# A change to a kernel

A Trainium2 kernel in Tile. Each change is traced through the code before it is run; then its result is given, and at the end why.

## The inputs

From the reference program:

~~~python
D_MODEL = 1024
BATCH = 1
SEQ = 512
DEPTH = 2
N_A_LAYERS = DEPTH // 2
N_B_LAYERS = DEPTH - N_A_LAYERS
CONV_WIDTH = 31
N_HEADS = 16
HEAD_DIM = D_MODEL // N_HEADS
D_FF = 4 * D_MODEL
D_PLE = 256
Q_BLOCK = 128
EPS = 1e-6
NEG_BIG = -1e30
DEPTH_2 = 1
LRU_WIDTH = 512
LRU_HEADS = 8
LRU_HEAD_DIM = LRU_WIDTH // LRU_HEADS
LRU_CONV = 4
LRU_C = 8.0
MOBA_HEADS = 8
MOBA_HEAD_DIM = 64
MOBA_WIDTH = MOBA_HEADS * MOBA_HEAD_DIM
MOBA_BLOCK = 256
MOBA_TOPK = 3
MOBA_Q_CHUNK = 16
MEM_LEN = 256
XATTN_HEADS = 4
XATTN_HEAD_DIM = 128
XATTN_WIDTH = XATTN_HEADS * XATTN_HEAD_DIM
N_BRANCH = 3
IN_COLS = 2 * LRU_WIDTH + 3 * MOBA_WIDTH + XATTN_WIDTH + N_BRANCH * D_MODEL
D_FF_2 = 3 * D_MODEL
FFN_CONV = 3
NORM_EPS = 1e-6
_drawn_inputs = setup_inputs
def setup_inputs(seed=0):
    out = dict(first_inputs(seed))
    for name, value in second_inputs(seed + 1).items():
        if name != "x":
            out[name + "_2"] = value
    return out
def setup_inputs(seed=0):
    import zlib
    import numpy as np
    out = dict(_drawn_inputs(seed))
    spreads = {}
    factors = {'mix_norm': 2.74,
     'conv_b_pw1': 5.219,
     'conv_b_dw': 2.767,
     'conv_ln_b': 5.596,
     'kv_norm': 4.45,
     'ple_norm': 8.0,
     'mix_norm_gain_2': 3.655,
     'lru_b_a_2': 29.157,
     'lru_b_x_2': 8.0,
     'mem_norm_gain_2': 8.0,
     'ffn_norm_gain_2': 10.471,
     'ffn_conv_b_2': 29.439,
     'final_norm_gain_2': 22.872,
     'lru_conv_b_2': 3.156}
    for name, (base, spread) in spreads.items():
        noise = np.random.default_rng([zlib.crc32(name.encode()), seed]).standard_normal(out[name].shape)
        drawn = base * np.exp(spread * noise) if base else spread * noise
        out[name] = __import__('jax').numpy.asarray(drawn.astype(out[name].dtype))
    for name, factor in factors.items():
        out[name] = (out[name] * factor).astype(out[name].dtype)
    return out
~~~

## The kernel

This version passes the check below. Parts that the changes do not touch are left out, as marked.

~~~python
from contextlib import ExitStack
import numpy as np
import concourse.bass as bass
import concourse.tile as tile
from concourse import mybir
from concourse._compat import with_exitstack
F32 = mybir.dt.float32
F32R = mybir.dt.float32r
BF = mybir.dt.bfloat16
AF = mybir.ActivationFunctionType
ALU = mybir.AluOpType
AX = mybir.AxisListType
S = 512
D = 1024
KT = 8
EPS = 1e-6
TAPS = 31
MEM = 256
PW = 2048
NEG = -1e30
_VECS = [
    ("mix0", 8), ("mix1", 8), ("kvn", 8), ("ffn0", 8), ("ffn1", 8), ("ple0", 8), ("ple1", 8),
# ... lines 23 to 26 left out
_VOFF = {}
_n = 0
for _k, _c in _VECS:
    _VOFF[_k] = _n
    _n += _c
NV = _n
def _panel_keys():
# ... lines 34 to 46 left out
    ks += [("xa", i) for i in range(2)] + [("ga", i) for i in range(2)]
    ks += [("vm", 0), ("qk", 0), ("qk", 1)]
    for n in range(3):
        for h in range(2):
            if (n, h) == (0, 1):
                ks += [("vm", 1), ("qk", 2), ("qk", 3)]
            if (n, h) == (1, 0):
                ks += [("qx", i) for i in range(2)]
            ks += [("gl", n, 2 * h), ("br", n, h), ("gl", n, 2 * h + 1)]
    ks += [("out", i) for i in range(4)]
    for c in range(3):
        ks += [("gu", 8 * c + i) for i in range(8)] + [("dn", c, i) for i in range(4)]
    return ks
_KEYS = _panel_keys()
_PIDX = {k: i for i, k in enumerate(_KEYS)}
MM = 0.216
class Flow:
    def __init__(self):
        self.t = 0.0
        self.sides = []
        self.inside = False
    def tick(self, us):
        self.t += us
        if not self.inside:
            for s in list(self.sides):
                while not s["done"] and s["at"] <= self.t:
                    self.step(s)
    def step(self, s):
        outer, self.inside = self.inside, True
        try:
            s["at"] = max(self.t, s["at"]) + next(s["gen"])
        except StopIteration:
            s["done"] = True
            self.sides.remove(s)
        self.inside = outer
    def spawn(self, gen, delay=0.0):
        s = {"gen": gen, "at": self.t + delay, "done": False}
        self.sides.append(s)
        return s
    def finish(self, s):
        while not s["done"]:
            self.t = max(self.t, s["at"])
            self.step(s)
    def until(self, cond):
        n = 0
        while not cond():
            s = min(self.sides, key=lambda s: s["at"])
            self.t = max(self.t, s["at"])
            self.step(s)
            n += 1
            assert n < 10000
@with_exitstack
def kernel_body(ctx: ExitStack, tc, x_t, p_t, mem_t, vec, w, w_f, w_lru, rows, consts, out, upto=None):
    nc = tc.nc
    act, dve, pool, pe = nc.scalar, nc.vector, nc.gpsimd, nc.tensor
    cp = ctx.enter_context(tc.tile_pool(name="cp", bufs=1))
    wp = ctx.enter_context(tc.tile_pool(name="wp", bufs=2))
    tp = ctx.enter_context(tc.tile_pool(name="tp", bufs=NSLOT))
    sp = ctx.enter_context(tc.tile_pool(name="sp", bufs=8))
    pp = ctx.enter_context(tc.tile_pool(name="pp", bufs=2, space=bass.MemoryType.PSUM))
    dp = ctx.enter_context(tc.tile_pool(name="dp", bufs=1, space=bass.MemoryType.DRAM))
    ctx.enter_context(tc.manual_schedule())
    flow = Flow()
    tick = flow.tick
    uid = [0]
    def nm(p):
        uid[0] += 1
        return f"{p}{uid[0]}"
    def slot(dt=F32, p="t"):
        return tp.tile([128, S], dt, name=nm(p), tag="t", bufs=NSLOT)
    def mid(n, dt, p):
        return wp.tile([128, n], dt, name=nm(p), tag="mid", bufs=4)
    def bank(tag="mm", bufs=4):
        return pp.tile([128, S], F32, name=nm(tag), tag=tag, bufs=bufs)
    def small(n, p="s"):
        return sp.tile([128, n], F32, name=nm(p), tag=f"s{n}", bufs=12 if n < 8 else 2)
    dma = nc.sync.dma_start
    V = cp.tile([128, NV], F32, name="V")
    C = cp.tile([128, 257], F32, name="C")
    identb = cp.tile([128, 128], BF, name="identb")
    maskb = cp.tile([128, 128], BF, name="maskb")
    mhalf = cp.tile([128, 4], F32, name="mhalf")
    ident = C[:, 0:128]
    mean_col = C[:, 256:257]
    def col(name, f, tap=0, per=8):
        c = _VOFF[name] + tap * per + f
        return V[:, c:c + 1]
    raws, parts = {}, {}
    def load(i, pieces=1):
        if i < len(_KEYS) and i not in raws:
            r = wp.tile([128, PW], F32, name=nm("raw"), tag="raw", bufs=2)
            raws[i] = r
            c = PW // pieces
            return [lambda k=k: dma(r[:, c * k:c * k + c], w[i, :, c * k:c * k + c]) for k in range(pieces)]
        return []
    def splitting(i, pieces=4):
        hi = wp.tile([128, PW], F32R, name=nm("hi"), tag="hi", bufs=2)
        lo = wp.tile([128, PW], F32R, name=nm("lo"), tag="lo", bufs=2)
        parts[i] = (hi, lo)
        r = raws[i]
        c = PW // pieces
        for k in range(pieces):
            s = slice(c * k, c * k + c)
            act.copy(hi[:, s], r[:, s])
            (pool if LO_POOL(_KEYS[i]) else dve).tensor_sub(lo[:, s], r[:, s], hi[:, s].bitcast(F32))
            if k < pieces - 1:
                yield 1.2
    ahead = {}
    def prefetch(i, delay):
        for g in load(i) + load(i + 1):
            g()
        if i < len(_KEYS):
            ahead[i] = flow.spawn(splitting(i), delay)
    def panel(key, fetch=True):
        i = _PIDX[key]
        if i not in ahead:
            ahead[i] = flow.spawn(splitting(i))
        flow.finish(ahead[i])
        if fetch:
            prefetch(i + 1, PREFETCH)
        return parts[i]
    def mm3(ps, wh, wl, xh, xl, start, stop, cost=MM):
        pe.matmul(ps, wh, xh, start=start, stop=False)
        pe.matmul(ps, wh, xl, start=False, stop=False)
        pe.matmul(ps, wl, xh, start=False, stop=stop)
        tick(3 * cost)
    def gemm(ps, pan, c0, xs, width=256, ks=None, m=128):
        hi, lo = pan
        n = len(xs)
        for k in range(n) if ks is None else ks:
            if xs[k] is None:
                flow.until(lambda: xs[k] is not None)
            a = k * width + c0
            mm3(ps, hi[:, a:a + m], lo[:, a:a + m], xs[k][0], xs[k][1], k == 0, k == n - 1,
                MM * ps.shape[-1] / S)
    def couter(pan, xs, ks=None, banks=None):
        banks = banks or [bank(), bank()]
        for k in range(len(xs)) if ks is None else ks:
            for j in range(2):
                gemm(banks[j], pan, 128 * j, xs, ks=[k])
        return banks
    def pairs(keys, xs):
        for i, key in enumerate(keys):
            pan = panel(key)
            if i == 0:
                for j, ps in enumerate(couter(pan, xs)):
                    yield j, ps
            else:
                for j in range(2):
                    ps = bank()
                    gemm(ps, pan, 128 * j, xs)
                    yield 2 * i + j, ps
    def split(src, g=None, n=S, scale=None):
        xh, xl = slot(F32R, "xh"), slot(F32R, "xl")
        if g is None:
            act.copy(xh[:, :n], src)
            dve.tensor_sub(xl[:, :n], src, xh[:, :n].bitcast(F32))
        else:
            act.activation(xh[:, :n], src, AF.Copy, scale=g)
            dve.scalar_tensor_tensor(xl[:, :n], src, g, xh[:, :n].bitcast(F32), op0=ALU.mult, op1=ALU.subtract)
        return xh[:, :n], xl[:, :n]
    class Norm:
        def __init__(self, n=S, total=KT):
            self.ss, self.last, self.n, self.left = None, None, n, total
        def add(self, t, g=None):
            n = self.n
            self.left -= 1
            q = slot(p="sq")
            act.activation(q[:, :n], t, AF.Square, scale=1.0 if g is None else g)
            if self.ss is None:
                self.ss = q
            elif self.left == 0:
                self.last = q
            else:
                pool.tensor_add(self.ss[:, :n], self.ss[:, :n], q[:, :n])
        def mean(self):
            return fmean([self.ss, self.last], self.n)
    def fmean(tiles, n=S):
        nb = n // 128
        ps = bank("tp", 2)
        for b in range(nb):
            for i, t in enumerate(tiles):
                pe.matmul(ps[:, b:b + 1], t[:, 128 * b:128 * b + 128], mean_col, start=i == 0,
                          stop=i == len(tiles) - 1)
        tick(0.1 * nb)
        return ps[:, :nb]
    def rsqrt4(ps):
        nb = ps.shape[-1]
        v, r = small(4), small(4)
        dve.tensor_scalar(v[:, :nb], ps, EPS, None, op0=ALU.add)
        pool.tensor_tensor(r[:, :nb], v[:, :nb], mhalf[:, :nb], op=ALU.pow)
        return r
    def bcast(r4, nb=4, copy=True):
        ps = bank("tp", 2)
        for b in range(nb):
            pe.matmul(ps[:, 128 * b:128 * b + 128], r4[:, b:b + 1].to_broadcast([128, 128]), ident,
                      start=True, stop=True)
        tick(0.22 * nb)
        if not copy:
            return ps
        t = slot(p="rbc")
        act.copy(t[:, :128 * nb], ps[:, :128 * nb])
        return t
    class Front:
        def __init__(self, g=None, lag=4.0):
            self.g, self.lag = g, lag
            self.xs = [None] * KT
            self.norm = Norm()
            self.r4 = self.rbc = self.side = None
        def add(self, f, t):
            if self.g is not None:
                self.xs[f] = split(t, self.g(f))
            self.norm.add(t)
            if self.norm.left == 0:
                self.side = flow.spawn(self.chain(), self.lag)
        def chain(self):
            self.r4 = rsqrt4(self.norm.mean())
            yield 3.0
            self.rbc = bcast(self.r4)
        def get(self):
            flow.finish(self.side)
            return self.rbc
    h = []
    def done(tiles):
        for s in list(flow.sides):
            flow.finish(s)
        for f in range(KT):
            dma(out[f], tiles[f])
    dma(V, vec)
    first = load(0, 4)
    for f in range(KT):
        t = slot(p="h")
        (dma if f % 2 == 0 else nc.scalar.dma_start)(t, x_t[f])
        if f % 2 == 0:
            first[f // 2]()
        h.append(t)
    dma(C, consts)
    dve.memset(mhalf, -0.5)
    front = Front(lambda f: col("mix0", f))
    ahead[0] = flow.spawn(splitting(0, 4))
    flow.finish(ahead[0])
    for f in range(KT):
        front.add(f, h[f])
    dve.tensor_copy(identb, ident)
    dve.tensor_copy(maskb, C[:, 128:256])
    us, acc = [None] * KT, [None] * KT
    wdh, wdl = cp.tile([128, TAPS], F32R, name="wdh"), cp.tile([128, TAPS], F32R, name="wdl")
    def conv_dve(fs):
        for f in fs:
            while us[f] is None:
                yield 0.5
            u = us[f]
            a = bank("sc", 2)
            dve.tensor_scalar(a, u, col("w_dw", f, TAPS - 1), col("b_dw", f), op0=ALU.mult, op1=ALU.add)
            for j in range(TAPS - 1):
                sh = TAPS - 1 - j
                if j == TAPS - 2:
                    b = slot(p="acc")
                    act.copy(b[:, :sh], a[:, :sh])
                else:
                    b = a
                dve.scalar_tensor_tensor(b[:, sh:], u[:, :S - sh], col("w_dw", f, j), a[:, sh:],
                                         op0=ALU.mult, op1=ALU.add)
                if j % 2 == 1:
                    yield DVE_RATE[0]
            acc[f] = b
    def conv_pool(fs):
        for f in fs:
            while us[f] is None:
                yield 0.5
            u = us[f]
            a = slot(p="acc")
            act.activation(a, u, AF.Identity, scale=col("w_dw", f, TAPS - 1), bias=col("b_dw", f))
            for j in range(TAPS - 1):
                sh = TAPS - 1 - j
                t = slot(p="tap")
                act.activation(t[:, sh:], u[:, :S - sh], AF.Copy, scale=col("w_dw", f, j))
                pool.tensor_add(a[:, sh:], a[:, sh:], t[:, sh:])
                yield 1.35
            acc[f] = a
    def conv_pe(fs):
        for f in fs:
            while us[f] is None:
                yield 0.5
            uh, ul = us[f]
            s = slice(_VOFF["w_dw"] + f, _VOFF["w_dw"] + 8 * TAPS, 8)
            act.copy(wdh, V[:, s])
            dve.tensor_sub(wdl, V[:, s], wdh.bitcast(F32))
            a = slot(p="acc")
            pc = bank("tp", 2)
            def diags(j0):
                dh, dl = slot(F32R), slot(F32R)
                for j in range(j0, min(j0 + 4, TAPS)):
                    c = slice(128 * (j - j0), 128 * (j - j0) + 128)
                    act.activation(dh[:, c], ident, AF.Copy, scale=wdh[:, j:j + 1].bitcast(F32))
                    act.activation(dl[:, c], ident, AF.Copy, scale=wdl[:, j:j + 1].bitcast(F32))
                return dh, dl
            nxt = diags(0)
            yield 2.0
            for j0 in range(0, TAPS, 4):
                dh, dl = nxt
                if j0 + 4 < TAPS:
                    nxt = diags(j0 + 4)
                for j in range(j0, min(j0 + 4, TAPS)):
                    c = slice(128 * (j - j0), 128 * (j - j0) + 128)
                    mm3(pc, dh[:, c], dl[:, c], uh[:, j:j + S], ul[:, j:j + S], j == 0, j == TAPS - 1)
                yield 3.0
            act.activation(a, pc, AF.Identity, bias=col("b_dw", f))
            acc[f] = a
    convs = [flow.spawn(conv_dve(DVE_CONV)), flow.spawn(conv_pool(POOL_CONV)), flow.spawn(conv_pe(PE_CONV))]
    for f in range(KT):
        pan = panel(("pw1", f))
        pa, pg = bank(), bank()
        if f == 0:
            couter(pan, front.xs, banks=[pa, pg])
        else:
            gemm(pg, pan, 128, front.xs)
        rbc = front.get()
        ta, tg = slot(), slot()
        dve.tensor_mul(tg, pg, rbc)
        act.activation(tg, tg, AF.Sigmoid, bias=col("b_g", f))
        if f > 0:
            gemm(pa, pan, 0, front.xs)
        dve.tensor_mul(ta, pa, rbc)
        if f in PE_CONV:
            u, uh, ul = (mid(S + TAPS - 1, d, "u") for d in (F32, F32R, F32R))
            pool.memset(u[:, :TAPS - 1], 0.0)
            dve.scalar_tensor_tensor(u[:, TAPS - 1:], ta, col("b_a", f), tg, op0=ALU.add, op1=ALU.mult)
            act.copy(uh, u)
            dve.tensor_sub(ul, u, uh.bitcast(F32))
            us[f] = (uh, ul)
        else:
            u = slot(p="u")
            dve.scalar_tensor_tensor(u, ta, col("b_a", f), tg, op0=ALU.add, op1=ALU.mult)
            us[f] = u
    DVE_RATE[0] = DVE_RATE[1]
    prd = dp.tile([KT, 128, S], F32, name="prd")
    def ple_proj(l, keep):
        pan = panel(("plp", l))
        res = []
        px = []
        for k in range(2):
            t = slot(p="p")
            dma(t, p_t[l, k])
            px.append(split(t))
        for f in range(KT):
            ps = bank()
            gemm(ps, pan, 128 * f, px, width=1024)
            t = slot(p="pr")
            act.copy(t, ps)
            res.append(t)
            if not keep:
                dma(prd[f], t)
        return res
    pr = ple_proj(0, True)
    ple_proj(1, False)
    memd = dp.tile([4, 128, S], F32, name="memd")
    def mem_kv():
        mt, ms = [], []
        n = Norm(MEM)
        for f in range(KT):
            t = slot(p="mt")
            dma(t[:, :MEM], mem_t[f])
            mt.append(t)
        for f in range(KT):
            ms.append(split(mt[f][:, :MEM], col("memn", f), MEM))
            n.add(mt[f][:, :MEM])
        m4 = mbc = None
        for i in range(2):
            pan = panel(("mk", i))
            t = slot(p="mk")
            for j in range(2):
                ps = bank()
                gemm(ps[:, :MEM], pan, 128 * j, ms)
                if mbc is None:
                    m4 = rsqrt4(n.mean())
                    mbc = bcast(m4, 2)
                dve.tensor_mul(t[:, MEM * j:MEM * j + MEM], ps[:, :MEM], mbc[:, :MEM])
            dma(memd[i], t)
        vv = [slot(p="mv") for _ in range(2)]
        for i in range(2):
            pan = panel(("mv", i))
            for b in range(2):
                ps = bank()
                token_major(ps, pan, ms, b)
                act.activation(vv[b][:, 256 * i:256 * i + 256], ps[:, :256], AF.Copy, scale=m4[:, b:b + 1])
        for b in range(2):
            dma(memd[2 + b], vv[b])
    def token_major(ps, pan, xs, b):
        hi, lo = pan
        s = slice(128 * b, 128 * b + 128)
        for k in range(KT):
            c = slice(256 * k, 256 * k + 256)
            pe.matmul(ps[:, :256], xs[k][0][:, s], hi[:, c], start=k == 0, stop=False)
            pe.matmul(ps[:, :256], xs[k][0][:, s], lo[:, c], start=False, stop=False)
            pe.matmul(ps[:, :256], xs[k][1][:, s], hi[:, c], start=False, stop=k == KT - 1)
            tick(1.5 * MM)
    mem_kv()
    for s in convs:
        flow.finish(s)
    sm = slot(p="sm")
    order = list(DVE_CONV) + list(POOL_CONV) + list(PE_CONV)
    pool.tensor_add(sm, acc[0], acc[1])
    for f in range(2, KT - 1):
        pool.tensor_add(sm, sm, acc[f])
    ps = fmean([sm, acc[KT - 1]])
    m4 = small(4)
    dve.tensor_copy(m4, ps)
    mbc = bcast(m4, copy=False)
    ps = bank("tp", 2)
    sqs = []
    for f in range(KT):
        dve.tensor_sub(acc[f], acc[f], mbc)
        q = slot(p="sq")
        act.activation(q, acc[f], AF.Square)
        sqs.append(q)
    ps = fmean(sqs)
    rbc = bcast(rsqrt4(ps), copy=False)
    ys = [None] * KT
    front = Front(lambda f: col("ffn0", f))
    def ln_out():
        for f in range(KT):
            dve.tensor_mul(acc[f], acc[f], rbc)
            act.activation(acc[f], acc[f], AF.Silu, scale=col("ln_g", f), bias=col("ln_b", f))
            ys[f] = split(acc[f])
            yield 1.2
    side = flow.spawn(ln_out())
    for f, ps in pairs([("pw2", i) for i in range(4)], ys):
        dve.scalar_tensor_tensor(h[f], ps, col("b_pw2", f), h[f], op0=ALU.add, op1=ALU.add)
        front.add(f, h[f])
    if upto == "conv":
        return done(h)
    def ffn(l, front, nxt):
        for c in range(4):
            z = []
            for _, ps in pairs([("w1", l, c, i) for i in range(4)], front.xs):
                rbc = front.get()
                t = slot(p="z")
                dve.scalar_tensor_tensor(t, ps, 0.0, rbc, op0=ALU.max, op1=ALU.mult)
                act.activation(t, t, AF.Square)
                z.append(split(t))
            for f, ps in pairs([("w2", l, c, i) for i in range(4)], z):
                dve.tensor_add(h[f], ps, h[f])
                if c == 3:
                    nxt.add(f, h[f])
    def ple(l, front, pr, after):
        for f, ps in pairs([("plg", l, i) for i in range(4)], front.xs):
            rbc = front.get()
            t = slot()
            dve.tensor_mul(t, ps, rbc)
            act.activation(t, t, AF.Sigmoid)
            dve.tensor_mul(t, t, pr[f])
            dve.tensor_add(h[f], h[f], t)
            after(f)
    pf = Front(lambda f: col("ple0", f))
    ffn(0, front, pf)
    if upto == "ffn0":
        return done(h)
    front = Front(lambda f: col("mix1", f), 6.0)
    ple(0, pf, pr, lambda f: front.add(f, h[f]))
    if upto == "ple0":
        return done(h)
    def diag(t, i):
        a = t[:, 128 * i:128 * i + 128]
        return bass.AP(tensor=a.tensor, offset=a.offset, ap=[a.ap[0], [384, i + 1], [1, 128]])
    class Head:
        scale = 1.0
        def __init__(self, half, kt, qt, rows, vs, out, after, gate, vgate):
            self.half, self.kt, self.qt, self.rows, self.vs = half, kt, qt, rows, vs
            self.out, self.after, self.gate, self.vgate = out, after, gate, vgate
            self.a = slice(64 * half, 64 * half + 64)
            self.b = slice(64 - 64 * half, 128 - 64 * half)
            self.P, self.ps, self.pt = {}, {}, {}
        def steps(self, b):
# ... lines 521 to 523 left out
            for i in range(4):
                t = b + GAP * i
                yield t, lambda i=i: self.scores(i), None
                yield t + 0.4, lambda i=i: self.top(i), None
                yield t + 1.1, lambda i=i: self.exp(i), None
                yield t + 1.9, lambda i=i: self.unit(i), None
                yield t + LAG, lambda i=i: self.turn(i), None
# ... lines 531 to 539 left out
        def prep0(self):
            self.kk, self.k2, self.qq, self.q2 = (slot(F32R, p) for p in ("kk", "k2", "qq", "q2"))
            for t, r in zip((self.q2, self.k2), self.rows):
                dma(t[64:68].bitcast(F32), r.bitcast(F32))
            act.copy(self.kk[self.a], self.kt()[self.a])
            act.copy(self.qq[self.a], self.qt()[self.a])
        def prep1(self):
            a, b, kt, kk = self.a, self.b, self.kt(), self.kk
            dve.tensor_sub(self.k2[0:64], kt[a], kk[a].bitcast(F32))
            pool.tensor_scalar(kk[b], kt[a], 1.0, 0.0, op0=ALU.mult, op1=ALU.add)
        def prep2(self):
            a, b, qt, qq = self.a, self.b, self.qt(), self.qq
            dve.tensor_sub(qq[b], qt[a], qq[a].bitcast(F32))
            pool.tensor_scalar(self.q2[0:64], qt[a], 1.0, 0.0, op0=ALU.mult, op1=ALU.add)
        def keys(self, i):
            return 128 * (i + 1)
        def scores(self, i):
            n = self.keys(i)
            tb = slice(128 * i, n)
            ps = self.ps[i] = bank("sc", 2)
            pe.matmul(ps[:, :n], self.qq[:, tb], self.kk[:, :n], start=True, stop=False)
            pe.matmul(ps[:, :n], self.q2[0:68, tb], self.k2[0:68, :n], start=False, stop=False)
            pe.matmul(ps[:, tb], identb, maskb, start=False, stop=True)
            tick(2 * max(0.109, MM * n / S) + 0.056)
        def top(self, i):
            n = self.keys(i)
            self.nmx = small(1)
            dve.tensor_reduce(self.nmx, self.ps[i][:, :n], axis=AX.X, op=ALU.max, negate=True)
            if self.scale != 1.0:
                dve.tensor_scalar(self.nmx, self.nmx, self.scale, None, op0=ALU.mult)
        def exp(self, i):
            n = self.keys(i)
            P, self.l = slot(p="P"), small(1)
            act.activation(P[:, :n], self.ps.pop(i)[:, :n], AF.Exp, bias=self.nmx, scale=self.scale,
                           accum_out=self.l)
            self.P[i] = P
        def unit(self, i):
            P, rl, n = self.P[i], small(1), self.keys(i)
            dve.reciprocal(rl, self.l)
            pool.tensor_scalar(P[:, :n], P[:, :n], rl, 0.0, op0=ALU.mult, op1=ALU.add)
        def turn(self, i):
            P = self.P.pop(i)
            nb = self.keys(i) // 128
            self.pt[i] = pp.tile([128, 4, 128], F32, name=nm("ptp"), tag="tp", bufs=2)
            for j in range(nb):
                pe.transpose(self.pt[i][:, j], P[:, 128 * j:128 * j + 128], ident)
            tick(0.109 * nb)
        def part(self, t, i):
            return diag(t, i)
        def high(self, i):
            nb = self.keys(i) // 128
            if i == 0:
                self.pth, self.ptl = mid(TRI, F32R, "pth"), mid(TRI, F32R, "ptl")
            act.copy(self.part(self.pth, i), self.pt[i][:, :nb])
        def low(self, i):
            nb = self.keys(i) // 128
            dve.tensor_sub(self.part(self.ptl, i), self.pt.pop(i)[:, :nb], self.part(self.pth, i).bitcast(F32))
        def weigh(self):
            vs = self.vs()
            ps = self.po = bank()
            for j in range(4):
                c = slice(S * j, 384 * j + S)
                pe.matmul(ps[:, 128 * j:], vs[j], self.pth[:, c], start=j == 0, stop=False)
                pe.matmul(ps[:, 128 * j:], vs[j], self.ptl[:, c], start=False, stop=j == 3)
            tick(1.2)
        def out0(self):
            self.t = slot()
            act.copy(self.t[self.a], self.po[self.b])
        def out1(self):
            self.o = self.out()
            dve.tensor_add(self.o[self.a], self.po[self.a], self.t[self.a])
        def out2(self):
            self.y = slot(F32R, "yh"), slot(F32R, "yl")
            act.copy(self.y[0], self.o)
        def out3(self):
            dve.tensor_sub(self.y[1], self.o, self.y[0].bitcast(F32))
            self.after(self.y)
    class MemHead(Head):
        scale = 128 ** -0.5
        def __init__(self, hd, after):
            self.hd, self.after, self.half = hd, after, 1
            self.gate = self.vgate = None
            self.P, self.ps, self.pt = {}, {}, {}
        def keys(self, i):
            return MEM
        def prep0(self):
            self.qs = split(qx[self.hd])
        def prep1(self):
            hd = self.hd
            self.ks = split(memk[hd // 2][:, MEM * (hd % 2):MEM * (hd % 2) + MEM], None, MEM)
        def prep2(self):
            pass
        def scores(self, i):
            tb = slice(128 * i, 128 * i + 128)
            ps = self.ps[i] = bank("sc", 2)
            mm3(ps[:, :MEM], self.qs[0][:, tb], self.qs[1][:, tb], self.ks[0], self.ks[1], True, True, 0.109)
        def part(self, t, i):
            return t[:, :2 * S].rearrange("p (j c) -> p j c", j=2)[:, :, 128 * i:128 * i + 128]
        def weigh(self):
            ps = self.o = bank()
            hs = slice(128 * self.hd, 128 * self.hd + 128)
            for j in range(2):
                c = slice(S * j, S * j + S)
                mm3(ps, vsp[j][0][:, hs], vsp[j][1][:, hs], self.pth[:, c], self.ptl[:, c], j == 0, j == 1)
        def out0(self):
            pass
        def out1(self):
            pass
# ... lines 648 to 664 left out
        pan = panel(key)
# ... lines 666 to 680 left out
    def kv_splits():
        for f in range(KT):
            xkv[f] = split(h[f], col("kvn", f))
            yield 2.0
# ... lines 685 to 688 left out
    for f, ps in pairs([("q", i) for i in range(4)], front.xs):
        rbc = front.get()
        t = slot(p="q")
        dve.scalar_tensor_tensor(t, ps, 0.125, rbc, op0=ALU.mult, op1=ALU.mult)
        qraw[f] = t
        if f == 5:
# ... lines 695 to 714 left out
            fox = dp.tile([2, 16, 4, S], F32R, name="fox")
# ... lines 716 to 718 left out
    ks_, vs_, os_, ot_ = {}, {}, [None] * KT, {}
    def head(hd, kt, qt, rows, vs, ot, ys):
        p, half, g = hd // 2, hd % 2, hd // 4
        def out():
            if half == 0:
                ot[p] = slot(p="o")
            return ot[p]
        def after(y):
            ys[p] = y
            del ot[p], qt[p], kt[p]
        return Head(half, lambda: kt[p], lambda: qt[p], rows,
                    lambda: [v[:, 128 * (hd % 4):128 * (hd % 4) + 128] for v in vs[g]],
                    out, after, lambda: p in kt, lambda: g in vs)
    def fox_head(hd):
        return head(hd, ks_, qraw, (fox[0, hd], fox[1, hd]), vs_, ot_, os_)
    att = flow.spawn(attend([fox_head(i) for i in range(16)], FOX_PERIOD))
    for g in range(4):
        pan = panel(("k", g))
# ... lines 737 to 748 left out
    gemm(b2, pan1, 0, os_, ks=range(6))
    def o_evac(f, ps):
        dve.tensor_add(h[f], ps, h[f])
        nf.add(f, h[f])
# ... lines 753 to 756 left out
    gemm(b2, pan1, 0, os_, ks=(6, 7))
    o_evac(2, b2)
    flow.finish(att)
    ps = bank()
# ... lines 761 to 763 left out
        pan = panel(("o", i))
# ... lines 765 to 776 left out
    front = Front(lambda f: gg[:, f:f + 1], 6.0)
# ... lines 778 to 782 left out
    def to_second(f):
        n2.add(h[f], col("fin", f))
        front.add(f, h[f])
# ... lines 786 to 788 left out
    resid = dp.tile([KT, 128, S], F32, name="resid")
# ... lines 790 to 809 left out
    xs = front.xs
    wl = [slot(p="wl") for _ in range(2)]
# ... lines 812 to 814 left out
    def proj(key, dst):
        for f, ps in pairs([(key, i) for i in range(2)], xs):
            flow.until(lambda: "bc" in fac)
            t = slot(p=key)
            dve.tensor_mul(t, ps, fac["bc"])
            dst[f] = t
# ... lines 821 to 901 left out
    mob = dp.tile([36, S], F32R, name="mob")
    dma(mob.bitcast(F32), rr_[0:36].bitcast(F32))
    rbc, rc4 = fac["bc"], fac["r4"]
    qs_, ks_, vs_, ot_, yb = {}, {}, {}, {}, [None] * 4
    def qk(p):
        pan = panel(("qk", p))
        pq, pk = bank(), bank()
        gemm(pq, pan, 0, xs)
        qs_[p] = slot(p="q")
        dve.scalar_tensor_tensor(qs_[p], pq, 0.125, rbc, op0=ALU.mult, op1=ALU.mult)
        gemm(pk, pan, 128, xs)
        t = slot(p="k")
        dve.tensor_mul(t, pk, rbc)
        ks_[p] = t
    def moba_head(hd):
        return head(hd, ks_, qs_, (mob[32:36], mob[4 * hd:4 * hd + 4]), vs_, ot_, yb)
# ... lines 918 to 949 left out
    ms = [None] * KT
# ... lines 951 to 966 left out
    flow.finish(att)
    vsp = [split(t) for t in memv]
    yc = [None] * 4
    def mem_after(hd):
        return lambda y: yc.__setitem__(hd, y)
    att = flow.spawn(attend([MemHead(i, mem_after(i)) for i in range(4)], MEM_PERIOD))
    branch(1, 0, yb)
    branch(1, 1, yb)
    flow.finish(att)
    branch(2, 0, yc)
    branch(2, 1, yc)
    h = [slot(p="h") for _ in range(KT)]
    for f in range(KT):
        dma(h[f], resid[f])
    front = Front(lambda f: col("ffn2", f))
    for f, ps in pairs([("out", i) for i in range(4)], ms):
        dve.tensor_add(h[f], ps, h[f])
        front.add(f, h[f])
    if upto == "mix":
        return done(h)
    last = Front()
    for c in range(3):
        z = []
        for i in range(8):
            m = 8 * c + i
            pan = panel(("gu", m))
            pg, pu = bank(), bank()
            if i == 0:
                couter(pan, front.xs, banks=[pg, pu])
            else:
                gemm(pg, pan, 0, front.xs)
            rbc = front.get()
            g, t, up = slot(), slot(), slot()
            dve.tensor_mul(g, pg, rbc)
            dve.tensor_scalar(t, g, col("fcw", m, 2, 24), col("fcb", m), op0=ALU.mult, op1=ALU.add)
            for j in range(2):
                sh = 2 - j
                dve.scalar_tensor_tensor(t[:, sh:], g[:, :S - sh], col("fcw", m, j, 24), t[:, sh:],
                                         op0=ALU.mult, op1=ALU.add)
            act.activation(t, t, AF.Gelu_apprx_tanh)
            if i > 0:
                gemm(pu, pan, 128, front.xs)
            dve.tensor_mul(up, pu, rbc)
            dve.tensor_mul(t, t, up)
            z.append(split(t))
        for f, ps in pairs([("dn", c, i) for i in range(4)], z):
            dve.tensor_add(h[f], ps, h[f])
            if c == 2:
                last.add(f, h[f])
    rbc = last.get()
    for f in range(KT):
        t = slot(p="out")
        dve.scalar_tensor_tensor(t, h[f], col("fin2", f), rbc, op0=ALU.mult, op1=ALU.mult)
        (dma if f % 2 else nc.scalar.dma_start)(out[f], t)
NSLOT = 60
TRI = 1664
PREFETCH = 2.0
DVE_RATE = [2.0, 1.55]
POOL_CONV = (0, 3)
PE_CONV = (7,)
DVE_CONV = (1, 2, 4, 5, 6)
GAP = 2.0
LAG, LAG2 = 5.0, 4.0
FOX_PERIOD = 7.25
MOBA_PERIOD = 9.0
MEM_PERIOD = 9.0
LO_POOL = lambda key: key[0] in ("k", "v", "qk", "vm") or key[:2] in (("gl", 0), ("br", 0))
def _pack(inp):
    a = {k: np.asarray(v) for k, v in inp.items()}
    sq = lambda n: a[n][0]
    def wide(m, c0, n):
        k = m.shape[0] // 128
        return m[:, c0:c0 + n].reshape(k, 128, n).transpose(1, 0, 2).reshape(128, k * n)
    def two(m1, c1, m2, c2):
        k = m1.shape[0] // 128
        t = np.empty((128, k, 256), np.float32)
        t[:, :, :128] = m1[:, c1:c1 + 128].reshape(k, 128, 128).transpose(1, 0, 2)
        t[:, :, 128:] = m2[:, c2:c2 + 128].reshape(k, 128, 128).transpose(1, 0, 2)
        return t.reshape(128, k * 256)
    pw1, win = sq("conv_w_pw1"), sq("w_in_2")
    wk, wmem = a["w_kvf"], sq("w_mem_kv_2")
    def get(key):
        t = key[0]
        if t == "pw1":
            return two(pw1, 128 * key[1], pw1, D + 128 * key[1])
        if t == "plp":
            return wide(a["ple_w_proj"][key[1]], 0, 1024)
        if t == "mk":
            return wide(wmem, 256 * key[1], 256)
        if t == "mv":
            return wide(wmem, 512 + 256 * key[1], 256)
        if t == "pw2":
            return wide(sq("conv_w_pw2"), 256 * key[1], 256)
        if t == "q":
            return wide(sq("attn_w_q"), 256 * key[1], 256)
        if t == "k":
            return wide(wk, 256 * key[1], 256)
        if t == "v":
            return wide(wk, D + 256 * key[1], 256)
        if t == "o":
            return wide(sq("attn_w_o"), 256 * key[1], 256)
        if t == "w1":
            return wide(a["ffn_w1"][key[1]], 1024 * key[2] + 256 * key[3], 256)
        if t == "w2":
            return wide(a["ffn_w2"][key[1]][1024 * key[2]:1024 * key[2] + 1024], 256 * key[3], 256)
        if t == "plg":
            return wide(a["ple_w_gate"][key[1]], 256 * key[2], 256)
        if t in ("xa", "ga", "vm", "qx"):
            base = {"xa": 0, "ga": 512, "vm": 2048, "qx": 2560}[t]
            return wide(win, base + 256 * key[1], 256)
        if t == "qk":
            return two(win, 1024 + 128 * key[1], win, 1536 + 128 * key[1])
        if t == "br":
            return wide(sq("w_branch_2")[key[1]], 512 * key[2], 512)
        if t == "gl":
            return wide(win, 3072 + 1024 * key[1] + 256 * key[2], 256)
        if t == "out":
            return wide(sq("w_out_2"), 256 * key[1], 256)
        if t == "gu":
            return two(sq("w_ffn_gate_2"), 128 * key[1], sq("w_ffn_up_2"), 128 * key[1])
        if t == "dn":
            return wide(sq("w_ffn_down_2")[1024 * key[1]:1024 * key[1] + 1024], 256 * key[2], 256)
        raise KeyError(key)
    w = np.empty((len(_KEYS), 128, PW), np.float32)
    for i, k in enumerate(_KEYS):
        w[i] = get(k)
    vec = np.zeros((128, NV), np.float32)
    def put(name, v):
        v = np.asarray(v).reshape(-1, 128).T
        vec[:, _VOFF[name]:_VOFF[name] + v.shape[1]] = v
    for i in range(2):
        put(f"mix{i}", a["mix_norm"][i])
# ... lines 1099 to 1101 left out
    put("fin", a["final_norm"])
    put("b_a", sq("conv_b_pw1")[:D])
    put("b_g", sq("conv_b_pw1")[D:])
    put("b_dw", sq("conv_b_dw"))
    put("ln_g", sq("conv_ln_g"))
    put("ln_b", sq("conv_ln_b"))
    put("b_pw2", sq("conv_b_pw2"))
    put("w_dw", sq("conv_w_dw"))
    put("mix2", sq("mix_norm_gain_2"))
    put("memn", sq("mem_norm_gain_2"))
    put("ffn2", sq("ffn_norm_gain_2"))
    put("fin2", a["final_norm_gain_2"])
# ... lines 1114 to 1119 left out
    put("fcb", sq("ffn_conv_b_2"))
    vec[:16, _VOFF["b_f"]] = a["b_f"]
    lru = np.zeros((128, 2, 4, 128), np.float32)
    for i, n in enumerate(("lru_w_a_2", "lru_w_x_2")):
        for hd in range(8):
            s = 64 * (hd % 2)
            lru[s:s + 64, i, hd // 2, s:s + 64] = sq(n)[hd]
    consts = np.zeros((128, 257), np.float32)
    consts[:, :128] = np.eye(128, dtype=np.float32)
    consts[:, 128:256] = np.triu(np.full((128, 128), NEG, np.float32), 1)
    consts[:, 256] = 1.0 / D
    rows = np.zeros((36, S), np.float32)
    pos = np.arange(S, dtype=np.float32)
    for hd in range(8):
        slope = 2.0 ** -(hd + 1)
        rows[4 * hd] = -slope
        rows[4 * hd + 1] = slope * pos
    rows[32] = pos
    rows[33] = 1.0
    return {
        "x_t": a["x"][0].T.reshape(8, 128, S),
        "p_t": a["p"][:, 0].transpose(0, 2, 1).reshape(2, 2, 128, S),
        "mem_t": a["mem_2"][0].T.reshape(8, 128, MEM),
        "vec": vec,
        "w": w,
        "w_f": wide(wk, 2 * D, 16),
        "w_lru": lru.reshape(128, 1024),
        "rows": rows,
        "consts": consts,
    }
def kernel(**inputs):
    import concourse.bacc as _bacc
    from concourse.bass_utils import run_bass_kernel_spmd as _run
    nc = _bacc.Bacc("TRN2", target_bir_lowering=False, num_devices=1)
    arrays, args = {}, {}
    for name, v in _pack(inputs).items():
        v = np.ascontiguousarray(v)
        arrays[f"in_{name}"] = v
        args[name] = nc.dram_tensor(f"in_{name}", v.shape, F32, kind="ExternalInput").ap()
    args["out"] = nc.dram_tensor("out", (8, 128, S), F32, kind="ExternalOutput").ap()
    with tile.TileContext(nc) as tc:
        kernel_body(tc, **args)
    r = _run(nc, [arrays], core_ids=[0])
    got = r.results[0]["out"]
    return np.ascontiguousarray(got.reshape(D, S).T)[None]
~~~

## The check

Each version is built for the chip and then run in the instruction-level simulator with its race detector on. The run must end, and the outputs must be finite and agree with the reference within bounds. A version can fail by a data race, a semaphore race, a deadlock, NaN or inf, wrong values, a read of memory that it has not written, or a refusal by the build. The simulator fills memory that was never written with NaN and refuses most reads of bytes that still belong to an earlier tile. Tile gives a tile its slot at its first write; tiles of one tag take their slots in the order in which the code first writes them, while other ready work may be reordered; a deadlock over slots is found when the kernel is built.

## Change 1, to the kernel above

~~~diff
--- before.py
+++ after.py
@@ -96,7 +96,7 @@
             n += 1
             assert n < 10000
 @with_exitstack
-def kernel_body(ctx: ExitStack, tc, x_t, p_t, mem_t, vec, w, w_f, w_lru, rows, consts, out, upto=None):
+def kernel_body(ctx: ExitStack, tc, gain0, x_t, p_t, mem_t, vec, w, w_f, w_lru, rows, consts, out, upto=None):
     nc = tc.nc
     act, dve, pool, pe = nc.scalar, nc.vector, nc.gpsimd, nc.tensor
     cp = ctx.enter_context(tc.tile_pool(name="cp", bufs=1))
@@ -152,10 +152,17 @@
             if k < pieces - 1:
                 yield 1.2
     ahead = {}
+    def panel32(key):
+        i = _PIDX[key]
+        for g in load(i) + load(i + 1):
+            g()
+        if _KEYS[i + 1][0] not in FULL32:
+            prefetch(i + 1, PREFETCH)
+        return raws[i]
     def prefetch(i, delay):
         for g in load(i) + load(i + 1):
             g()
-        if i < len(_KEYS):
+        if i < len(_KEYS) and _KEYS[i][0] not in FULL32:
             ahead[i] = flow.spawn(splitting(i), delay)
     def panel(key, fetch=True):
         i = _PIDX[key]
@@ -272,44 +279,87 @@
             flow.finish(s)
         for f in range(KT):
             dma(out[f], tiles[f])
-    dma(V, vec)
+    G0 = cp.tile([128, KT], F32, name="G0")
+    dma(G0, gain0)
     first = load(0, 4)
     for f in range(KT):
         t = slot(p="h")
-        (dma if f % 2 == 0 else nc.scalar.dma_start)(t, x_t[f])
         if f % 2 == 0:
             first[f // 2]()
+        (nc.scalar.dma_start if f % 2 else dma)(t, x_t[f])
         h.append(t)
     dma(C, consts)
+    dma(V, vec)
     dve.memset(mhalf, -0.5)
-    front = Front(lambda f: col("mix0", f))
+    front = Front(lambda f: G0[:, f:f + 1])
     ahead[0] = flow.spawn(splitting(0, 4))
+    for f in range(KT):
+        if f % 2 == 0 and not ahead[0]["done"]:
+            flow.step(ahead[0])
+        front.add(f, h[f])
     flow.finish(ahead[0])
-    for f in range(KT):
-        front.add(f, h[f])
     dve.tensor_copy(identb, ident)
     dve.tensor_copy(maskb, C[:, 128:256])
     us, acc = [None] * KT, [None] * KT
-    wdh, wdl = cp.tile([128, TAPS], F32R, name="wdh"), cp.tile([128, TAPS], F32R, name="wdl")
-    def conv_dve(fs):
+    wd, uhl = {}, {}
+    def conv_pe(fs):
         for f in fs:
             while us[f] is None:
                 yield 0.5
+            n = PE_TAPS[f]
+            j0 = TAPS - n
+            uh, ul = uhl[f]
+            c0 = _VOFF["w_dw"] + f + 8 * j0
+            wv = V[:, c0:c0 + 8 * n - 7:8]
+            wh, wl = (sp.tile([128, n], d, name=nm("wd"), tag="wd", bufs=4) for d in (F32R, F32R))
+            act.copy(wh, wv)
+            dve.tensor_sub(wl, wv, wh.bitcast(F32))
+            a = pre[f] = bank("sc", 2)
+            def diags(q):
+                dh, dl = slot(F32R), slot(F32R)
+                for j in range(q, min(q + 4, n)):
+                    c = slice(128 * (j - q), 128 * (j - q) + 128)
+                    act.activation(dh[:, c], ident, AF.Copy, scale=wh[:, j:j + 1].bitcast(F32))
+                    act.activation(dl[:, c], ident, AF.Copy, scale=wl[:, j:j + 1].bitcast(F32))
+                return dh, dl
+            yield 1.0
+            nxt = diags(0)
+            yield 2.5
+            for q in range(0, n, 4):
+                dh, dl = nxt
+                if q + 4 < n:
+                    nxt = diags(q + 4)
+                for j in range(q, min(q + 4, n)):
+                    c = slice(128 * (j - q), 128 * (j - q) + 128)
+                    mm3(a, dh[:, c], dl[:, c], uh[:, j0 + j:j0 + j + S], ul[:, j0 + j:j0 + j + S],
+                        j == 0, j == n - 1)
+                yield PE_PACE
+            ready.add(f)
+    pre, ready = {}, set()
+    def conv_dve(fs):
+        for f in fs:
+            while us[f] is None or (f in PE_TAPS and f not in ready):
+                yield 0.5
             u = us[f]
-            a = bank("sc", 2)
-            dve.tensor_scalar(a, u, col("w_dw", f, TAPS - 1), col("b_dw", f), op0=ALU.mult, op1=ALU.add)
-            for j in range(TAPS - 1):
+            n = PE_TAPS.get(f, 0)
+            b = slot(p="acc")
+            if n:
+                a = pre[f]
+                act.activation(a if n < TAPS else b, a, AF.Identity, bias=col("b_dw", f))
+            else:
+                a = bank("sc", 2)
+                dve.tensor_scalar(a, u, col("w_dw", f, TAPS - 1), col("b_dw", f), op0=ALU.mult, op1=ALU.add)
+                n = 1
+            for j in range(TAPS - n - 1, -1, -1):
                 sh = TAPS - 1 - j
-                if j == TAPS - 2:
-                    b = slot(p="acc")
+                if j == 0:
                     act.copy(b[:, :sh], a[:, :sh])
-                else:
-                    b = a
-                dve.scalar_tensor_tensor(b[:, sh:], u[:, :S - sh], col("w_dw", f, j), a[:, sh:],
+                dve.scalar_tensor_tensor((a if j else b)[:, sh:], u[:, :S - sh], col("w_dw", f, j), a[:, sh:],
                                          op0=ALU.mult, op1=ALU.add)
-                if j % 2 == 1:
+                if j % 2 == 0:
                     yield DVE_RATE[0]
             acc[f] = b
+            ended.append(f)
     def conv_pool(fs):
         for f in fs:
             while us[f] is None:
@@ -322,38 +372,11 @@
                 t = slot(p="tap")
                 act.activation(t[:, sh:], u[:, :S - sh], AF.Copy, scale=col("w_dw", f, j))
                 pool.tensor_add(a[:, sh:], a[:, sh:], t[:, sh:])
-                yield 1.35
+                yield POOL_PACE
             acc[f] = a
-    def conv_pe(fs):
-        for f in fs:
-            while us[f] is None:
-                yield 0.5
-            uh, ul = us[f]
-            s = slice(_VOFF["w_dw"] + f, _VOFF["w_dw"] + 8 * TAPS, 8)
-            act.copy(wdh, V[:, s])
-            dve.tensor_sub(wdl, V[:, s], wdh.bitcast(F32))
-            a = slot(p="acc")
-            pc = bank("tp", 2)
-            def diags(j0):
-                dh, dl = slot(F32R), slot(F32R)
-                for j in range(j0, min(j0 + 4, TAPS)):
-                    c = slice(128 * (j - j0), 128 * (j - j0) + 128)
-                    act.activation(dh[:, c], ident, AF.Copy, scale=wdh[:, j:j + 1].bitcast(F32))
-                    act.activation(dl[:, c], ident, AF.Copy, scale=wdl[:, j:j + 1].bitcast(F32))
-                return dh, dl
-            nxt = diags(0)
-            yield 2.0
-            for j0 in range(0, TAPS, 4):
-                dh, dl = nxt
-                if j0 + 4 < TAPS:
-                    nxt = diags(j0 + 4)
-                for j in range(j0, min(j0 + 4, TAPS)):
-                    c = slice(128 * (j - j0), 128 * (j - j0) + 128)
-                    mm3(pc, dh[:, c], dl[:, c], uh[:, j:j + S], ul[:, j:j + S], j == 0, j == TAPS - 1)
-                yield 3.0
-            act.activation(a, pc, AF.Identity, bias=col("b_dw", f))
-            acc[f] = a
-    convs = [flow.spawn(conv_dve(DVE_CONV)), flow.spawn(conv_pool(POOL_CONV)), flow.spawn(conv_pe(PE_CONV))]
+            ended.append(f)
+    ended = []
+    convs = [flow.spawn(conv_dve(DVE_CONV)), flow.spawn(conv_pool(POOL_CONV)), flow.spawn(conv_pe(list(PE_TAPS)))]
     for f in range(KT):
         pan = panel(("pw1", f))
         pa, pg = bank(), bank()
@@ -368,30 +391,35 @@
         if f > 0:
             gemm(pa, pan, 0, front.xs)
         dve.tensor_mul(ta, pa, rbc)
-        if f in PE_CONV:
-            u, uh, ul = (mid(S + TAPS - 1, d, "u") for d in (F32, F32R, F32R))
-            pool.memset(u[:, :TAPS - 1], 0.0)
-            dve.scalar_tensor_tensor(u[:, TAPS - 1:], ta, col("b_a", f), tg, op0=ALU.add, op1=ALU.mult)
-            act.copy(uh, u)
-            dve.tensor_sub(ul, u, uh.bitcast(F32))
-            us[f] = (uh, ul)
-        else:
-            u = slot(p="u")
-            dve.scalar_tensor_tensor(u, ta, col("b_a", f), tg, op0=ALU.add, op1=ALU.mult)
-            us[f] = u
+        u = slot(p="u")
+        dve.scalar_tensor_tensor(u, ta, col("b_a", f), tg, op0=ALU.add, op1=ALU.mult)
+        if f in PE_TAPS:
+            uh, ul = (mid(S + TAPS - 1, F32R, "u") for _ in range(2))
+            pool.memset(uh[:, :TAPS - 1].bitcast(F32), 0.0)
+            pool.memset(ul[:, :TAPS - 1].bitcast(F32), 0.0)
+            act.copy(uh[:, TAPS - 1:], u)
+            dve.tensor_sub(ul[:, TAPS - 1:], u, uh[:, TAPS - 1:].bitcast(F32))
+            uhl[f] = uh, ul
+        us[f] = u
     DVE_RATE[0] = DVE_RATE[1]
     prd = dp.tile([KT, 128, S], F32, name="prd")
+    def gemm32(ps, raw, c0, xs, width, m=128):
+        n = len(xs)
+        for k in range(n):
+            a = k * width + c0
+            pe.matmul(ps, raw[:, a:a + m], xs[k], start=k == 0, stop=k == n - 1)
+            tick(4 * MM * ps.shape[-1] / S)
     def ple_proj(l, keep):
-        pan = panel(("plp", l))
+        raw = panel32(("plp", l))
         res = []
         px = []
         for k in range(2):
             t = slot(p="p")
             dma(t, p_t[l, k])
-            px.append(split(t))
+            px.append(t)
         for f in range(KT):
             ps = bank()
-            gemm(ps, pan, 128 * f, px, width=1024)
+            gemm32(ps, raw, 128 * f, px, 1024)
             t = slot(p="pr")
             act.copy(t, ps)
             res.append(t)
@@ -402,22 +430,22 @@
     ple_proj(1, False)
     memd = dp.tile([4, 128, S], F32, name="memd")
     def mem_kv():
-        mt, ms = [], []
+        mt = []
         n = Norm(MEM)
         for f in range(KT):
             t = slot(p="mt")
             dma(t[:, :MEM], mem_t[f])
-            mt.append(t)
+            mt.append(t[:, :MEM])
         for f in range(KT):
-            ms.append(split(mt[f][:, :MEM], col("memn", f), MEM))
-            n.add(mt[f][:, :MEM])
+            n.add(mt[f])
+            act.activation(mt[f], mt[f], AF.Copy, scale=col("memn", f))
         m4 = mbc = None
         for i in range(2):
-            pan = panel(("mk", i))
+            raw = panel32(("mk", i))
             t = slot(p="mk")
             for j in range(2):
                 ps = bank()
-                gemm(ps[:, :MEM], pan, 128 * j, ms)
+                gemm32(ps[:, :MEM], raw, 128 * j, mt, 256)
                 if mbc is None:
                     m4 = rsqrt4(n.mean())
                     mbc = bcast(m4, 2)
@@ -425,10 +453,13 @@
             dma(memd[i], t)
         vv = [slot(p="mv") for _ in range(2)]
         for i in range(2):
-            pan = panel(("mv", i))
+            raw = panel32(("mv", i))
             for b in range(2):
                 ps = bank()
-                token_major(ps, pan, ms, b)
+                for k in range(KT):
+                    pe.matmul(ps[:, :256], mt[k][:, 128 * b:128 * b + 128], raw[:, 256 * k:256 * k + 256],
+                              start=k == 0, stop=k == KT - 1)
+                    tick(2 * MM)
                 act.activation(vv[b][:, 256 * i:256 * i + 256], ps[:, :256], AF.Copy, scale=m4[:, b:b + 1])
         for b in range(2):
             dma(memd[2 + b], vv[b])
@@ -444,32 +475,30 @@
     mem_kv()
     for s in convs:
         flow.finish(s)
-    sm = slot(p="sm")
-    order = list(DVE_CONV) + list(POOL_CONV) + list(PE_CONV)
-    pool.tensor_add(sm, acc[0], acc[1])
-    for f in range(2, KT - 1):
-        pool.tensor_add(sm, sm, acc[f])
-    ps = fmean([sm, acc[KT - 1]])
     m4 = small(4)
-    dve.tensor_copy(m4, ps)
+    dve.tensor_copy(m4, fmean([acc[f] for f in ended]))
     mbc = bcast(m4, copy=False)
-    ps = bank("tp", 2)
+    mbs = slot(p="mbs")
+    act.copy(mbs, mbc)
     sqs = []
-    for f in range(KT):
-        dve.tensor_sub(acc[f], acc[f], mbc)
+    for i, f in enumerate(ended):
+        if i % 3 == 1:
+            pool.tensor_sub(acc[f], acc[f], mbs)
+        else:
+            dve.tensor_sub(acc[f], acc[f], mbc)
         q = slot(p="sq")
         act.activation(q, acc[f], AF.Square)
         sqs.append(q)
-    ps = fmean(sqs)
-    rbc = bcast(rsqrt4(ps), copy=False)
+    rbc = bcast(rsqrt4(fmean(sqs)), copy=False)
     ys = [None] * KT
     front = Front(lambda f: col("ffn0", f))
     def ln_out():
         for f in range(KT):
             dve.tensor_mul(acc[f], acc[f], rbc)
             act.activation(acc[f], acc[f], AF.Silu, scale=col("ln_g", f), bias=col("ln_b", f))
+            yield 0.3
             ys[f] = split(acc[f])
-            yield 1.2
+            yield 0.9
     side = flow.spawn(ln_out())
     for f, ps in pairs([("pw2", i) for i in range(4)], ys):
         dve.scalar_tensor_tensor(h[f], ps, col("b_pw2", f), h[f], op0=ALU.add, op1=ALU.add)
@@ -1021,16 +1050,19 @@
 NSLOT = 60
 TRI = 1664
 PREFETCH = 2.0
-DVE_RATE = [2.0, 1.55]
+DVE_RATE = [1.6, 1.5]
 POOL_CONV = (0, 3)
-PE_CONV = (7,)
-DVE_CONV = (1, 2, 4, 5, 6)
+DVE_CONV = (1, 2, 4, 5, 6, 7)
+PE_TAPS = {6: 14, 7: 15}
+PE_PACE = 1.0
+POOL_PACE = 1.35
+FULL32 = ("plp", "mk", "mv")
 GAP = 2.0
 LAG, LAG2 = 5.0, 4.0
 FOX_PERIOD = 7.25
 MOBA_PERIOD = 9.0
 MEM_PERIOD = 9.0
-LO_POOL = lambda key: key[0] in ("k", "v", "qk", "vm") or key[:2] in (("gl", 0), ("br", 0))
+LO_POOL = lambda key: key[0] in ("pw1", "k", "v", "qk", "vm") or key[:2] in (("gl", 0), ("br", 0))
 def _pack(inp):
     a = {k: np.asarray(v) for k, v in inp.items()}
     sq = lambda n: a[n][0]
@@ -1137,6 +1169,7 @@
     rows[32] = pos
     rows[33] = 1.0
     return {
+        "gain0": a["mix_norm"][0].reshape(8, 128).T,
         "x_t": a["x"][0].T.reshape(8, 128, S),
         "p_t": a["p"][:, 0].transpose(0, 2, 1).reshape(2, 2, 128, S),
         "mem_t": a["mem_2"][0].T.reshape(8, 128, MEM),
~~~

### Trace

1. Hunks in order.
- Signature: new DRAM input `gain0`.
- `panel32`, `prefetch`: keys in `FULL32` skip the hi/lo split; tags "raw", "hi", "lo".
- Start-up: tile `G0` [128, 8]; `dma(V, vec)` moved last; `splitting(0, 4)` interleaved with `front.add`.
- `conv_pe`: f = 6, 7, tags "wd" (bufs 4), "sc", "t".
- `conv_dve`: reversed tap loop, takes `pre[f]`; list `ended`.
- pw1 loop: `uh`, `ul` in tag "mid", F32R, written by `pool.memset` through `.bitcast(F32)`.
- `gemm32`, `ple_proj`, `mem_kv`: fp32 matmuls from `raws`; `mt[f]` scaled in place.
- LayerNorm: `fmean` over eight tiles, SBUF copy `mbs`, one "tp" tile fewer.
- Constants and `_pack`.

2. Start-up. `G0` is written by `dma(G0, gain0)` before any `split`. `gain0` has the layout of `put("mix0")`: `reshape(8, 128).T`. `first[f // 2]()` runs at f = 0, 2, 4, 6, so all four pieces of `raws[0]` are traced before `splitting(0, 4)`. The four `flow.step` calls write pieces 0 to 3; the fourth ends the generator, and `finish` then does nothing. `dma(V, vec)` precedes the first `col()` read, which is in the pw1 loop.

3. "raw" slots (bufs 2). Can a load wait on a reader that waits on it? Lines 34 to 46 of `_panel_keys` are left out; the call order pw1, plp, mk, mv, pw2 is used. `panel(("pw1", 7))` at index i calls `load` on i+1 and i+2 (plp0, plp1); i+1 is already loaded, and raw i+2 takes the slot of raw i, already split. `panel32(plp0)` loads nothing new and skips `prefetch`. `panel32(plp1)` loads mk0 into the slot of plp0, whose matmuls are all traced. At mv1 (index j), `load(j+1)` takes the slot of mv0, and `prefetch(j+1)` traces `load(j+2)`, which needs the slot of mv1 itself, before mv1's matmuls. That DMA sits on the sync queue. The matmuls need raw mv1, `mt` and "mm" banks, all loaded or freed by earlier work. Behind it on sync, within `mem_kv`, come only `dma(memd[2 + b], vv[b])`. No cycle forms.

4. Tap indices. f = 6: n = 14, j0 = 17, `wv` columns `c0 .. c0+8*13`, 14 values, taps 17 to 30. Tap J reads `uh[:, J:J+512]`, which is u[t + J − 30], the shift `sh = 30 − J`. J = 30 ends at column 542 = S + 30. `conv_dve` then runs j = 16 down to 0. f = 7: n = 15, j0 = 16, DVE j = 15 to 0. Other f: tap 30 first, n = 1, j = 29 to 0. At j = 0, sh = 30: `act.copy(b[:, :30], a[:, :30])` and the DVE write `b[:, 30:]` cover all of `b`. All 31 taps and the bias appear once.

5. PSUM accumulation in `pre[f]`. `mm3` sets start at j == 0 only, and every matmul covers the whole 512-column bank. The ScalarE bias and DVE taps follow `ready.add(f)`, after the last matmul; no matmul returns to that bank. Each DVE tap has one PSUM tensor input, `a`. ScalarE and DVE reads of `a` at j = 0 share a tile, which Tile orders.

6. "sc" slots (bufs 2). Users in the conv phase are conv_dve's banks for f = 1, 2, 4, 5 and `pre[6]`, `pre[7]`. A DVE feature takes about 15 × 1.6 = 24 µs of flow time; a pw1 panel takes 48 × 0.216 = 10.4 µs. us[1] arrives near 21, so f1 runs 21–45, f2 45–69, f4 69–92, f5 92–115, f6 from 115, f7 from about 128. us[6] arrives near 73; `pre[6]` is first written near 76, after the release point of f2's bank. conv_pe moves to f = 7 at about 83 and first writes `pre[7]` near 87. At that point f4's bank and `pre[6]` hold both slots. `pre[7]` waits for f4's bank, whose last taps are traced near 92.

7. Following that. After `pre[7]` takes f4's slot, the two slots hold `pre[6]` and `pre[7]`. conv_dve next asks `bank("sc", 2)` for f = 5. The last readers of `pre[6]` are conv_dve's f = 6 taps, traced after f = 5 on the same DVE queue. Does the scheduler move f6's taps ahead? All but the last depend only on `pre[6]`, `us[6]` and `V`, but `tc.manual_schedule()` is in force, and what it permits is left open here. The timing needs a second count.

8. Recount. In `Flow.step`, `at = max(t, at) + yield`. Sides step only when `not self.inside`, so conv_pe's `mm3` ticks advance `t` without stepping conv_dve. `gemm` ticks 3 × 0.216 per k, so a panel is 16 × 0.648 = 10.4 µs, as used. Each conv_dve step rounds up to the next 0.648 tick, about 1.9 µs, so a feature takes nearer 29 µs. Without conv_pe's ticks, f1 then runs 21–50, f2 50–79, f4 79–106. `pre[6]` is first written near 76 while f2 is live, `pre[7]` near 95 while f4 and `pre[6]` are live. Write order of the tag: f1, f2, pre6, f4, pre7, f5. The conclusion of step 7 holds on both counts: f5's first write comes with `pre[6]` and `pre[7]` both unread. A further cycle is close: `pre[7]`'s matmul blocks TensorE until f4 ends, while ScalarE evacuations of "mm" banks traced before f4's last taps need later TensorE work.

9. Writers of F32R tiles. `uh` and `ul` are F32R matmul operands whose first 30 columns come from `pool.memset(uh[:, :TAPS - 1].bitcast(F32), 0.0)`. The removed block zeroed an F32 tile `u` and filled `uh` whole with `act.copy(uh, u)`, and `ul` with a DVE write in F32R. Now bytes consumed as float32r are produced by a compute instruction typed float32. The memset itself is SBUF and legal on GpSimd, and all 542 columns are written. On whether the back end accepts such a producer, the Trainium skill does not say; the value 0.0 is exact in either type. This stays an open refusal risk.

10. Remaining places. `gemm32` has both operands F32; plp uses k = 0, 1, width 1024, last slice ends at 2048. `n.add(mt[f])` traces the Square before the in-place scale on ScalarE, so the norm uses unscaled values. `pool.tensor_sub` reads `mbs` in SBUF, never PSUM. "tp" order: mean, `mbc`, variance, `rbc`; `mbc` is released after its subtractions, which precede the squares. Tag "wd" adds a few hundred bytes, and `wdh`, `wdl` go. "mid" holds four tiles in four slots.

11. Weighing. Indices, values and initialisation check out. The "sc" tag has three wanted tiles for two slots when f = 5 starts, with the releasing reads queued behind the blocked `dve.tensor_scalar` in program order; this rests on printed lines and two timing counts. It is escaped only if f6's or f7's taps are reordered ahead. Such a slot deadlock is found at scheduling, before any back-end check on the memset of step 9, so it ranks first. The forecast is a deadlock found at build.

Verdict before the run: it deadlocks (chance of passing: 14 in 100).

### Result

The version deadlocked.

~~~text
DeadlockException: Deadlock detected!
Tile raw202_1196 (needed by I-1197, InstDMACopy from kernel.py::140) is waiting for a slot of tag 'raw' of pool 'wp' (bufs=2); all of that tag's slots are held by raw122_741, raw138_843.
Tile sc171_1039 (needed by I-1081, InstMatmult from kernel.py::176) is waiting for a slot of tag 'sc' of pool 'pp' (bufs=2); all of that tag's slots are held by sc144_857, sc159_987.
If the tiles on a line above must be live at the same time, raise bufs= for their tag or give some of them another tag.
  line 1193, in kernel: with tile.TileContext(nc) as tc:
~~~

## Trying a fix

Step 8's closing cycle is the fault: `sc171_1039`, wanted by TensorE at I-1081, is `pre[7]`; `sc144_857` and `sc159_987` are `pre[6]` and the f = 4 bank. `raw202_1196` waits downstream, likely for the first `plp` matmuls. `pre[7]` needs a bank outside "sc"; "tp" can spare exactly one.

~~~diff
--- before.py
+++ after.py
@@ -315,5 +315,5 @@
             act.copy(wh, wv)
             dve.tensor_sub(wl, wv, wh.bitcast(F32))
-            a = pre[f] = bank("sc", 2)
+            a = pre[f] = bank("tp" if pre else "sc", 2)
             def diags(q):
                 dh, dl = slot(F32R), slot(F32R)
~~~

With `pre` empty f = 6 keeps "sc"; f = 7 takes "tp". At most `pre[6]` and one DVE bank then hold "sc", so f = 5 follows f = 4. `mem_kv` needs "tp" only briefly, one tile after another, so the second slot serves `n.mean()` and `bcast`. PSUM stays at eight banks. The main remaining risk is a build refusal, hidden so far, of the float32 memset that feeds the float32r matmuls. Chance of passing: 72 in 100.

The patched version passed the check.

The run confirms that one "sc" accumulator fewer lets the build finish, and that the memset of step 9 passes; the patched version was not run on a chip. The patch cures the fault and keeps both TensorE accumulators, but ties up one "tp" slot, so `fmean` and `bcast` in `mem_kv` take turns on the other. That the "raw" wait falls to the `plp` matmuls rests on left-out `_panel_keys` lines.

## Why change 1 failed

The first rule comes from the check: Tile gives a tile its slot at its first write; with all of the tag's slots held, as in the message, that write waits here until a holder's last reader has run. Before the change `pc` used "tp", and `conv_dve` took "sc" one feature at a time, so no TensorE accumulator waited in that tag for a bank whose last readers stood behind TensorE work. After it, the ScalarE read of the f = 4 bank, `act.copy(b[:, :sh], a[:, :sh])`, stands behind an `act.copy(t, ps)` of `ple_proj`, whose matmuls stand behind the blocked one on TensorE. This link presumes that `tc.manual_schedule()` keeps traced order, and its place in `ple_proj` rests on counted flow times.

On a chip. The build stops while the instructions are being ordered, so no program exists and nothing reaches a chip.

The trace in hindsight. Steps 6 and 8 held the real waiter, but step 11 ranked another one first: "the blocked `dve.tensor_scalar`" is false, since the message names an `InstMatmult`. Step 7 is false at "After `pre[7]` takes f4's slot"; the build stops with that tile still waiting. Whether the f = 5 cycle would follow was not run; the patch removes it too.

The first count in step 6 is false: step 8 recounts a `conv_dve` feature at about 29 µs of flow time, not 24, so `pre[6]` is first written while f2's bank is still live and before f4's bank.

Step 9's doubt is settled for the build: the patched version keeps the `pool.memset` lines and passes. Step 3 rested on left-out `_panel_keys` lines, steps 6 and 8 on estimated flow times, and step 7 left `tc.manual_schedule()` open.

To carry over. When a change adds long-lived PSUM tiles to a tag shared by interleaved generators, list at each first write which tiles of the tag are live. For the first write that finds no free slot, check whether the holders' last readers queue behind work that needs the blocked engine.
